# A change to a kernel

A Trainium2 kernel in raw Bass. Each change is traced through the code before it is run; then its result is given, and at the end why.

## The inputs

From the reference program:

~~~python
D_MODEL = 1024
BATCH = 1
SEQ = 512
DEPTH = 1
N_META = 16
BLOCK = 128
META_PAD = BLOCK - N_META
HEAD_DIM = 64
SB_HEADS = (D_MODEL // 2) // HEAD_DIM
RWKV_HEADS = (D_MODEL // 2) // HEAD_DIM
SB_WIDTH = SB_HEADS * HEAD_DIM
RWKV_WIDTH = RWKV_HEADS * HEAD_DIM
MIX_WIDTH = SB_WIDTH + RWKV_WIDTH
D_FF = 2816
W_LORA = 32
A_LORA = 32
G_LORA = 96
N_RWKV_COLS = 3 * RWKV_WIDTH + W_LORA + A_LORA + G_LORA
IN_COLS = 3 * SB_WIDTH + N_RWKV_COLS
RMS_EPS = 1e-6
LNX_EPS = 64e-5
GRID_W = 64
A_HEADS = 4
B_HEADS = 8
NA_ROWS_MAX = 8
NA_COLS = 16
C_HEADS = 8
C_KV_HEADS = 2
WINDOW = 128
T5_BUCKETS = 32
T5_MAX_DIST = 128
N_BRANCH = 3
BRANCH_W = 512
A_COLS = 3 * A_HEADS * 2 * HEAD_DIM
B_COLS = 3 * B_HEADS * HEAD_DIM
C_COLS = (C_HEADS + 2 * C_KV_HEADS) * HEAD_DIM
IN_COLS_2 = A_COLS + B_COLS + C_COLS
EPS = 1e-6
NEG = -1e30
_drawn_inputs = setup_inputs
def setup_inputs(seed=0):
    out = dict(first_inputs(seed))
    for name, value in second_inputs(seed + 1).items():
        if name != "x":
            out[name + "_2"] = value
    return out
def setup_inputs(seed=0):
    import zlib
    import numpy as np
    out = dict(_drawn_inputs(seed))
    spreads = {}
    factors = {'ffn1_norm': 4.651,
     'mix_norm': 2.909,
     'rwkv_w_up': 3.522,
     'rwkv_k_k': 20.167,
     'rwkv_k_a': 2.77,
     'rwkv_lnx_w': 21.291,
     'rwkv_lnx_b': 21.362,
     'ffn2_norm': 6.824,
     'lambda_q2_2': 4.614,
     'lambda_k2_2': 175.288,
     'subln_gain_2': 2.885,
     'sink_logits_2': 66.333,
     'norm_ffn2_2': 3.049}
    for name, (base, spread) in spreads.items():
        noise = np.random.default_rng([zlib.crc32(name.encode()), seed]).standard_normal(out[name].shape)
        drawn = base * np.exp(spread * noise) if base else spread * noise
        out[name] = __import__('jax').numpy.asarray(drawn.astype(out[name].dtype))
    for name, factor in factors.items():
        out[name] = (out[name] * factor).astype(out[name].dtype)
    return out
~~~

## The kernel

This version passes the check below. Parts that the changes do not touch are left out, as marked.

~~~python
import itertools
import math
from contextlib import ExitStack
import numpy as np
import concourse.bass as bass
from concourse import mybir
F32 = mybir.dt.float32
F32R = mybir.dt.float32r
ALU = mybir.AluOpType
ACT = mybir.ActivationFunctionType
AX = mybir.AxisListType
D = 1024
DT = D // 128
NM, SEQ = 16, 512
L = NM + SEQ
# ... lines 16 to 18 left out
HD = 64
# ... lines 20 to 23 left out
CH = 64
# ... lines 25 to 42 left out
LP = FRONT + L
VECS = {}
def _vec_columns():
    at = 0
# ... lines 47 to 105 left out
    steps = [("p", 0, 1), ("p", 0, 5), ("p", 0, 2), ("root", 0, 0), ("p", 0, 6)]
# ... lines 107 to 113 left out
    last = FT - 1
# ... lines 115 to 127 left out
    last = downs(2)
# ... lines 129 to 143 left out
        self.done, ring, steps = {}, [], 0
# ... lines 145 to 157 left out
        self.items, self.at, self.half, self.freed = [], {}, [], []
        pairs, last = [], 0
# ... lines 160 to 185 left out
        self.loads, self.slot, self.loaded, self.wait, self.width = [], {}, {}, {}, {}
        free = {x: (0, None) for x in range(NR)}
# ... lines 188 to 250 left out
        self.engine, self.sems, self.passed = engine, sems, {}
    def wait_ge(self, name, value):
        if value > self.passed.get(name, 0):
            self.passed[name] = value
            self.engine.wait_ge(self.sems[name], value + GOES_ON.get(name, ("", 0))[1])
def taken_in_turn(takes, slots):
    at = {}
    for i, (name, _) in enumerate(takes):
        at[name] = (i % slots, takes[i - slots][1] if i >= slots else ("load", 0))
    return at
def pairs_in_turn(takes, released, first=0):
    at = {}
    for i, (name, end) in enumerate(takes):
        pair = (first + i) % 4
        at[name] = (pair, (released[2 * pair], released[2 * pair + 1]))
# ... lines 266 to 341 left out
def build(nc, dram, out):
    ctx = ExitStack()
    with ctx:
        S = {name: ctx.enter_context(nc.semaphore("s_" + name)) for name in SEMAPHORES}
# ... lines 346 to 357 left out
        X, at = place("X", 0, DT, L)
        WR, at = place("WR", at, NR, SLOT)
        WH, at = place("WH", at, NSPLIT, SLOT, dtype=F32R)
        WL, at = place("WL", at, NSPLIT, SLOT, dtype=F32R)
        CST, at = place("CST", at, NCONST)
        VEC, at = place("VEC", at, NVEC)
        RT, at = place("RT", at, L)
        TMP, at = place("TMP", at, 4, L)
        SM, at = place("SM", at, 64)
        ENDS, at = place("ENDS", at, 4, 1 + SEQ // CH)
# ... lines 368 to 370 left out
        NHI, at = place("NHI", at, DT, L, dtype=F32R)
        NLO, at = place("NLO", at, DT, L, dtype=F32R)
        FREE = at
        ACC_2, _ = place("ACC_2", total_cols // 8 * 8 - 2 * L, L)
        ACC, _ = place("ACC", (total_cols - L) // 8 * 8, L)
        OPH, at = place("OPH", AT_N, 6, 4, HALF, dtype=F32R)
        OPL, at = place("OPL", at, 6, 4, HALF, dtype=F32R)
        HH_A, at = place("HH_A", at, HS // 2, L, dtype=F32R)
        FILLER, _ = place("FILLER", at, 512)
        HL_A, at = place("HL_A", at, HS // 2, L, dtype=F32R)
        T4H, at = place("T4H", at, 4, HALF, dtype=F32R)
        WH_LAST, at = place("WH_LAST", at, 512, dtype=F32R)
        WL_LAST, at = place("WL_LAST", at, 512, dtype=F32R)
        assert at <= FREE + 16 * L + 5 * SEQ
        HH_B, at = place("HH_B", FREE + 16 * L + 5 * SEQ, HS // 2, L, dtype=F32R)
        HL_B, at = place("HL_B", at, HS // 2, L, dtype=F32R)
        TMPU, at = place("TMPU", at, 2, L)
        META, at = place("META", at, 2, DT, NM)
        FOLD, at = place("FOLD", at, 24)
        T14, at = place("T14", FREE + 22 * L + 10 * SEQ, 4, HALF)
        G12, at = place("G12", at, 2, HALF)
        T2F, at = place("T2F", at, 4, HALF)
        T3F, at = place("T3F", at, 4, HALF)
        WR_MORE, _ = place("WR_MORE", at - 8 * HALF, NX, SLOT)
        SUMS, at = place("SUMS", at, 4, 512)
        T4L, at = place("T4L", at, 4, HALF, dtype=F32R)
        NEGS, at = place("NEGS", at, 4, 8)
        assert at <= total_cols // 8 * 8 - 2 * L
        PS = ctx.enter_context(nc.psum_tensor("PS", [128, 8, 512], F32))
        bias_rows = nc.dram_tensor("bias_rows", [2, 12, NREL], F32).ap()
        KEEP = FREE + DT * L
        Y_S, at = place("Y_S", FREE - 192, 4, L)
        AT_KAPPA = at
        assert AT_KAPPA + 4 * LP == KEEP
        QK, at = place("QK", KEEP, 8, L)
        V, AT_RKV = place("V", at, 5, 512)
        GAP = AT_RKV - AT_KAPPA
        CHANNELS, _ = place("CHANNELS", AT_KAPPA, 2 * GAP)
        BOTH = CHANNELS.rearrange("p (w n) -> p w n", w=2)
        AREA = CHANNELS[:, GAP:GAP + 12 * LP].rearrange("p (a n) -> p a n", a=12)
        KAPPA = CHANNELS[:, 0:4 * LP].rearrange("p (a n) -> p a n", a=4)
        RHO, BETA, VV = AREA[:, 0:4, :], AREA[:, 4:8, :], AREA[:, 8:12, :]
        WA, at = place("WA", AT_RKV + 12 * LP, L)
        XG, AFTER_XG = place("XG", at, L)
        RAW, at_t = place("RAW", AFTER_XG, 2, L + 1)
        AFTER, _ = place("AFTER", AFTER_XG, 1792)
        BONUS, AFTER_BONUS = place("BONUS", AFTER_XG, 4, L)
        CHI, AT_END = place("CHI", AFTER_BONUS, 4, LP)
        KAPPA_T, BETA_T, RHO_T, CHI_T, VV_T = (t[:, :, FRONT:LP] for t in (KAPPA, BETA, RHO, CHI, VV))
        LORA, at = place("LORA", AT_END, 2, 512)
        KROOT, at = place("KROOT", at, HALF)
        assert at <= total_cols
        T_EVEN, at = place("T_EVEN", FREE, 3, L)
        assert at <= AT_KAPPA
        T_LAST, at = place("T_LAST", at_t, L)
        assert at <= AFTER_BONUS
        WORK = [(T_EVEN[:, 0, :], T_EVEN[:, 1, :], T_EVEN[:, 2, :]), (TMP[:, 2, :], TMP[:, 3, :], T_LAST)]
        KEEPS, at = place("KEEPS", AT_N, 4, 1344)
        PROD, at = place("PROD", at, 1344)
        assert at <= FREE - 192
        RENEW, at = place("RENEW", AT_END, 1344)
        assert at <= total_cols
        TURNED = [TMP.rearrange("p a n -> p (a n)")[:, 0:1792], AFTER]
        LORA_G, at = place("LORA_G", AT_END, 512)
        SMALL_1, at = place("SMALL_1", at, 768)
        assert at <= total_cols
        chunk_homes, chunk_turned = [], []
# ... lines 438 to 449 left out
        at = chunk_home(0, AT_N, None)
        at = chunk_home(1, at, SMALL_1)
        at = chunk_home(2, at, flat_tmp[:, 0:768])
        assert at <= FREE - 192
        at = chunk_home(3, KEEP, flat_tmp[:, 768:1536])
        RS, SA = (flat_tmp[:, 1536 + 256 * i:1792 + 256 * i].rearrange("p (a n) -> p a n", a=4) for i in range(2))
        ST, at = place("ST", at, 2, 4, HD)
        STT, at = place("STT", at, 4, HD)
        BCV4, at = place("BCV4", at, 3, 4, HD)
        chunk_turned.append(BCV4)
        Y_R, _ = place("Y_R", AT_RKV - 4 * L, 4, L)
        assert at <= AT_RKV - 4 * L
        CEN, at = place("CEN", AFTER_BONUS, 4, L)
        HROOT, at = place("HROOT", at, 128)
        assert at <= AT_END
        YHI, _ = place("YHI", KEEP, DT, L, dtype=F32R)
        YLO, _ = place("YLO", AT_RKV, DT, L, dtype=F32R)
        QK2, at = place("QK2", FREE, 22, L)
        VA, at = place("VA", at, 5, 512)
        VB, at = place("VB", at, 5, 512)
        VC, AFTER_V = place("VC", at, 5, 128)
        ROWS, at = place("ROWS", AFTER_V, 2, NREL)
        HOT, at = place("HOT", at, NREL)
        TAB, at = place("TAB", at, 12)
        WIN, at = place("WIN", at, NREL)
        YL, at = place("YL", AFTER_V, 8, SEQ, dtype=F32R)
        VT, _ = place("VT", AFTER_V + 8 * SEQ - 64, 4, L)
        OA, at = place("OA", at, 16, 128)
        VMB, at = place("VMB", at, 6, 128)
        STAT, at = place("STAT", at, 6, 5, 2)
        NSINK, at = place("NSINK", at, NH)
        NORMS, at = place("NORMS", at, 4, 16)
        SQUARED, at = place("SQUARED", at, 128)
        assert at <= total_cols
        flat = TMP.rearrange("p a n -> p (a n)")
        VBO = flat[:, 0:1536].rearrange("p (a n) -> p a n", a=3)
        VCT = TMP[:, 3, :]
        YH, at = place("YH", FREE, 12, SEQ, dtype=F32R)
        MH, at = place("MH", at, DT, SEQ, dtype=F32R)
        ML_FIRST, _ = place("ML_FIRST", at, 2, SEQ, dtype=F32R)
        YL_C, at = place("YL_C", FREE + 22 * L, 4, SEQ, dtype=F32R)
        ML_REST, at = place("ML_REST", at, DT - 2, SEQ, dtype=F32R)
        ML = [ML_FIRST[:, m, :] if m < 2 else ML_REST[:, m - 2, :] for m in range(DT)]
        assert at <= AFTER_V - 640
        P, at = place("P", AT_N, 6, L)
        PT, at = place("PT", at, 2, 896)
        HANK, at = place("HANK", at, 2, 912)
# ... lines 497 to 499 left out
        def cst(name, rows=128, cols=128):
            return CST[0:rows, CONSTS[name]:CONSTS[name] + cols]
# ... lines 502 to 981 left out
        def pe_square_sums(e, q, f, src, k, opens=False):
# ... lines 983 to 986 left out
            for t in ((4, 3) if f == 2 else (s,)):
# ... lines 988 to 994 left out
                for i, a, n in tiles_in(R):
                    last = e.matmul(at[:, i:i + 1], data[:, a:a + 128], cst("ones", 128, 1), start=opens, stop=k == DT - 1,
                                    skip_group_check=True)
# ... lines 998 to 1229 left out
        def dve_second_tile(e, q, f, n):
# ... lines 1231 to 1234 left out
            for x in range(2):
                src = PS[:, du_bank(n, 4), 0:wide(R)] if x == 0 else half_of(u if n % 2 else t, R, 1)
# ... lines 1237 to 1345 left out
        def pe_end(e, q):
            _, free = pair_of["down", 3, 2, DT - 1]
# ... lines 1348 to 1394 left out
        def pe_values(e, q, name, cols):
            per = SLOT // cols
            taken = [pair_of[name, x] for x in range(3)]
# ... lines 1398 to 1412 left out
        def act_values(e, q, name, cols, dst, s, done, between=None):
# ... lines 1414 to 1420 left out
            for t, (a, n) in enumerate(TOK):
                pair, _ = pair_of[name, t // 2]
# ... lines 1423 to 1429 left out
        def dve_grid_head(e, q, name, i, at, by):
            pair, _ = pair_of["head", "qk2", i]
# ... lines 1432 to 1566 left out
        def dve_shift(e, q, j, unit):
            name, i = unit
            if name == "in_wag":
                rows, mu, dst = ((64, vec("mu_wa", 0, 0, 64), WA[0:64, :]), (96, vec("mu_g", 0, 0, 96), XG[0:96, :]))[i]
            else:
                rows, mu, dst = 128, vec("mu", i), (RHO_T, CHI_T, VV_T)[i // 4][:, i % 4, :]
# ... lines 1573 to 1700 left out
        def pe_breaking(e, q):
            q.wait_ge("v_out", 5)
            for kind, p, x, y in sb_order:
# ... lines 1704 to 1728 left out
                if kind == "v":
# ... lines 1730 to 1736 left out
                    for n, t, at, o, w in pieces:
                        for half in range(2):
                            h = 2 * p + half
                            last = e.matmul(PS[HD * half:HD * half + HD, 7, o:o + w], V[0:n, t, h * HD:(h + 1) * HD],
                                            TURNED[half][0:n, at:at + w], start=t == 0, stop=t == 4,
                                            skip_group_check=True)
                    last.then_inc(S["sb_val"], 1)
        def act_breaking(e, q):
            for name, made in ("chi", 4), ("rho", 4), ("beta", 4), ("kappa", 8):
                q.wait_ge(name, made)
            for kind, p, x, y in sb_order:
# ... lines 1748 to 1755 left out
                if kind == "t":
# ... lines 1757 to 1761 left out
                    e.activation(TURNED[x][0:rows, at:at + w], PS[0:rows, 4 + n % 3, 0:w],
                                 ACT.Copy).then_inc(S["sb_pt"], 1)
        def dve_breaking(e, q):
# ... lines 1765 to 1767 left out
            def copied(p):
                q.wait_ge("sb_val", p + 1)
                e.tensor_copy(Y_S[:, p, NM:L], PS[:, 7, 0:SEQ]).then_inc(S["sb_copy"], 1)
            for h in range(NH):
# ... lines 1772 to 1774 left out
                e.tensor_tensor_scan(PROD[:, ::-1], KEEPS[:, h % 4, ::-1], RENEW[:, ::-1], 0.0, ALU.mult,
                                     ALU.add).then_inc(S["sb_scan"], 1)
# ... lines 1777 to 1783 left out
        def pool_breaking(e, q):
# ... lines 1785 to 1787 left out
            for k, at in enumerate((143, 415, 943, 1343)):
                q.wait_ge("sb_ends", k + 1)
                e.memset(RENEW[:, at:at + 1], 1.0).then_inc(S["sb_ends"], 1)
            q.wait_ge("sb_z", 24)
            e.memset(ST[:, 0], 0.0).then_inc(S["cleared"], 1)
# ... lines 1793 to 1832 stand in the diff
            return m.unsqueeze(1).broadcast_to([128, 4, CH * n])
        heads_in_turn = [(p, slice(HD * half, HD * half + HD), slice(HD - HD * half, 2 * HD - HD * half))
                         for p in range(4) for half in range(2)]
        def wide_of_pairs(t):
            return t.rearrange("p a w n -> p a (w n)")
        def pe_rwkv(e, q):
            q.wait_ge("beta", 4)
            q.wait_ge("kappa", 8)
            q.wait_ge("ends", 4)
            q.wait_ge("chi", 4)
# ... lines 1843 to 1877 stand in the diff
                                    last = e.matmul(PS[HD:128, bank, at:at + 64], src[HD:128, p, tok],
# ... lines 1879 to 1967 stand in the diff
            for c, k in mixed_order:
                NB, XC, TU, LT, PM, VH = chunk_homes[c % 4]
                BCV = chunk_turned[c % 5]
                if k == 1:
                    if c == 0:
                        for g in range(2):
                            q.wait_ge("turned", g + 1)
# ... lines 1975 to 1990 stand in the diff
                if 3 <= k < 13 and k % 2 == 1:
                    x = (k - 3) // 2
                    q.wait_ge("half", pm_at[c, x])
                    e.activation(PM, four(chunk_bank["half", c, x][0]), ACT.Copy).then_inc(S["pm"], 1)
                if k == 14:
                    q.wait_ge("solved", c + 1)
                    q.wait_ge("outs", c - 1)
                    e.activation(SA, four(chunk_bank["solve", c][0]), ACT.Copy, scale=-1.0).then_inc(S["sa"], 1)
# ... lines 1999 to 2016 stand in the diff
                    mask = CST[:, CHUNK["first_t"]:CHUNK["first_t"] + 2 * CH].rearrange("p (w n) -> p w n", w=2)
                    bank = chunk_bank["tus", c][0]
                    e.tensor_tensor(TU, PS[:, bank:bank + 2, 0:256].rearrange("p w (a n) -> p w a n", a=4),
                                    mask.unsqueeze(2).broadcast_to([128, 2, 4, CH]), ALU.mult).then_inc(S["t1"], 1)
                    q.wait_ge("t1", c + 1)
                    ident = CST[:, CHUNK["ident"]:CHUNK["ident"] + CH].unsqueeze(1).broadcast_to([128, 8, CH])
                    both = TU.rearrange("p w a n -> p (w a) n")
                    e.tensor_tensor(both, both, ident, ALU.add).then_inc(S["tu"], 1)
                if 3 <= k < 13 and k % 2 == 0:
                    x = (k - 4) // 2
                    bank = chunk_bank["corner", c, x][0]
                    q.wait_ge("corner", tu_at[c, x + 1] - sum(1 for (c2, y), n in tu_at.items()
                                                              if y == 0 and n < tu_at[c, x + 1]))
                    if x < 4:
                        both = TU.rearrange("p w a n -> p w (a n)")
                        e.tensor_tensor(both, both, PS[:, bank:bank + 2, 0:256], ALU.add).then_inc(S["tu"], 1)
                    else:
                        e.tensor_tensor(TU[:, 1], TU[:, 1], four(bank + 1), ALU.add).then_inc(S["tu"], 1)
# ... lines 2035 to 2041 stand in the diff
                if k == 13:
# ... lines 2043 to 2051 stand in the diff
                                    ALU.mult).then_inc(S["state"], 1)
        def pool_rwkv(e, q):
            q.wait_ge("rho", 4)
            for c, k in mixed_order:
                NB, XC, TU, LT, PM, VH = chunk_homes[c % 4]
                BCV = chunk_turned[c % 5]
                if 3 <= k < 13 and k % 2 == 1:
                    x = (k - 3) // 2
                    q.wait_ge("nb", c + 1)
                    q.wait_ge("half", pm_at[c, x - 1] if x else 0)
                    q.wait_ge("lt", pm_at[c, x] - 1)
                    e.tensor_tensor(LT, NB[:, :, 0], chunk_const(f"level_{LEVELS[x]}"), ALU.mult).then_inc(S["lt"], 1)
# ... lines 2064 to 2067 left out
        def pe_out_part(e, q, m, k, first):
# ... lines 2069 to 2072 left out
            hi, lo = YHI[:, k, NM:L], YLO[:, k, NM:L]
            o = PS[:, out_bank("w_out", m), :]
            e.matmul(o, wh, hi, start=first, stop=False, skip_group_check=True)
            e.matmul(o, wh, lo, start=False, stop=False, skip_group_check=True)
# ... lines 2077 to 2083 stand in the diff
            for c in range(4):
                q.wait_ge("csq", c + 1)
                for a in range(4):
                    last = e.matmul(PS[32 * a:32 * a + 32, SUM_BANK, 0:128], cst("head_of")[:, 32 * c:32 * c + 32],
# ... lines 2088 to 2093 left out
            for c in range(4):
                for a in range(4):
                    rows = slice(32 * a, 32 * a + 8)
                    last = e.matmul(PS[:, CEN_BANK[a], 128 * c:128 * c + 128], cst(f"of_head_{c}")[rows, :],
                                    HROOT[rows, :], start=c == 0, stop=True, skip_group_check=True)
# ... lines 2099 to 2101 left out
            for c in range(4):
# ... lines 2103 to 2107 left out
                        pe_out_part(e, q, 2, k, k == 0)
                if c >= 2:
                    q.wait_ge("fin", c - 1)
                e.matmul(PS[:, GATE_BANK[c], :], LORA_G[0:96, 128 * c:128 * c + 128], XG[0:96, NM:L], start=True,
# ... lines 2112 to 2118 stand in the diff
            for c in range(4):
                e.activation(CEN[:, c, NM:L], PS[:, CEN_BANK[c], :], ACT.Copy, scale=vec("lnx_w", c)).then_inc(S["mean"], 1)
            q.wait_ge("m2", 1)
            e.activation(HROOT, PS[:, SUM_BANK, 0:128], ACT.Sqrt, bias=EPSV[:, 1:2], scale=1.0 / HD).then_inc(S["sdev"], 1)
            for c in range(4):
                q.wait_ge("fin", c + 1)
                e.activation(YHI[:, 4 + c, NM:L], Y_R[:, c, NM:L], ACT.Copy).then_inc(S["y_hi"], 1)
# ... lines 2126 to 2132 stand in the diff
                e.tensor_tensor(YLO[:, k, NM:L], Y_S[:, k, NM:L], YHI[:, k, NM:L].bitcast(F32),
                                ALU.subtract).then_inc(S["y_lo"], 1)
            q.wait_ge("sdev", 1)
            e.reciprocal(HROOT, HROOT).then_inc(S["srec"], 1)
# ... lines 2137 to 2140 left out
            def finish(c):
                q.wait_ge("nt1", c + 1)
                q.wait_ge("bonus", c + 1)
                e.scalar_tensor_tensor(out=CEN[:, c, NM:L], in0=CEN[:, c, NM:L], scalar=vec("lnx_b", c),
                                       in1=BONUS[:, c, NM:L], op0=ALU.add, op1=ALU.add).then_inc(S["nt2"], 1)
                q.wait_ge("nt2", c + 1)
                q.wait_ge("gated", c + 1)
                e.tensor_tensor(Y_R[:, c, NM:L], CEN[:, c, NM:L], PS[:, GATE_BANK[c], :], ALU.mult).then_inc(S["fin"], 1)
            def rest(c):
                q.wait_ge("y_hi", 4 + c + 1)
                e.tensor_tensor(YLO[:, 4 + c, NM:L], Y_R[:, c, NM:L], YHI[:, 4 + c, NM:L].bitcast(F32),
# ... lines 2152 to 2232 left out
        def act_project_2(e, q):
            for i, name in enumerate(heads_2):
# ... lines 2235 to 2242 left out
                if i == 20:
                    for t, cols in enumerate(grid_tiles):
                        n = cols.stop - cols.start
                        dst = VB[0:n, t, :] if t < 5 else VBO[:, t - 5, :]
# ... lines 2247 to 2250 left out
                if i == C_LAST:
                    pair, _ = pair_of["c_t",]
# ... lines 2253 to 2580 left out
        def sync_strip(e, q, kind, h):
# ... lines 2582 to 2589 left out
            for row, head, first, dims, at, n in pieces:
                src = bass.AP(tensor=bias_rows.tensor, offset=(row * 12 + head) * NREL + first, ap=[[1, 128]] + dims)
                dst = HANK[:, s % 2, at:at + n]
                if len(dims) == 2:
                    dst = dst.rearrange("p (a b) -> p a b", b=dims[1][1])
# ... lines 2595 to 2899 left out
~~~

## The check

Each version is built for the chip and then run in the instruction-level simulator with its race detector on. The run must end, and the outputs must be finite and agree with the reference within bounds. A version can fail by a data race, a semaphore race, a deadlock, NaN or inf, wrong values, a read of memory that it has not written, or a refusal by the build. The simulator fills memory that was never written with NaN and refuses most reads of bytes that still belong to an earlier tile.

## Change 1, to the kernel above

~~~diff
--- before.py
+++ after.py
@@ -1793,40 +1793,48 @@
             q.wait_ge("sb_scan", 8)
             e.dma_start(LORA_G[0:96, :], dram["g_up"]).then_inc(S["gate_up"], 16)
         mixed_order = [(c, r - 4 * c) for r in range(4 * 8 + 16) for c in range(9) if 0 <= r - 4 * c < 16]
+        TURNED_AT = {1: 2, 2: 0, 3: 1}
         def turned_out(c, g):
-            return "bcv", 2 + 6 * c + (2 * g + 2 if c < 8 else g + 1)
+            at = (1, 2, 0)[g]
+            return "bcv", 2 + 6 * c + (2 * at + 2 if c < 8 else at + 1)
+        GROWTH_BANK = 3
         chunk_takes, two_takes, tu_at = [], [], {}
         pm_at, tus = {}, 0
-        for c, k in mixed_order:
-            if k == 0:
-                chunk_takes += [(("nb", c), ("nb", c + 1)), (("xc", c), ("xc", c + 1))]
-            if k == 1:
-                tus += 1
-                tu_at[c, 0] = tus
-                two_takes.append((("tus", c), ("t1", c + 1)))
-                if c == 0:
-                    chunk_takes += [(("first", g), ("bcv", g + 1)) for g in range(2)]
-                chunk_takes += [(("tr", c, g), turned_out(c, g)) for g in range(3)]
-            if k == 2:
-                chunk_takes.append((("xv", c), ("vh", c + 1)))
-            if 3 <= k < 13 and k % 2 == 1:
-                pm_at[c, (k - 3) // 2] = len(pm_at) + 1
-                chunk_takes.append((("half", c, (k - 3) // 2), ("pm", len(pm_at))))
-            if 3 <= k < 13 and k % 2 == 0:
-                tus += 1
-                tu_at[c, (k - 2) // 2] = tus
-                two_takes.append((("corner", c, (k - 4) // 2), ("tu", tus)))
-            if k == 12 and 2 <= c < 6:
-                chunk_takes.append((("bs", c - 2), ("bonus", c - 1)))
-            if k == 13:
-                chunk_takes.append((("ks", c), ("rs", c + 1)))
-            if k == 14:
-                chunk_takes.append((("solve", c), ("sa", c + 1)))
-            if k == 15:
-                chunk_takes += [(("update", c), ("grown", c + 1))]
-                if c > 0:
-                    chunk_takes += [(("outs", c), ("yb", c))]
-        chunk_bank = taken_in_turn(chunk_takes, 4)
+        for r in range(4 * 8 + 16):
+            steps = {k: (r - k) // 4 for k in range(r % 4, 16, 4) if 0 <= r - k < 36}
+            for k in sorted(steps, reverse=True):
+                c = steps[k]
+                if k == 13:
+                    chunk_takes.append((("ks", c), ("rs", c + 1)))
+                if k == 14:
+                    chunk_takes.append((("solve", c), ("sa", c + 1)))
+                    if 2 in steps:
+                        chunk_takes.append((("xc", steps[2]), ("xc", steps[2] + 1)))
+                if 3 <= k < 13 and k % 2 == 1:
+                    pm_at[c, (k - 3) // 2] = len(pm_at) + 1
+                    chunk_takes.append((("half", c, (k - 3) // 2), ("pm", len(pm_at))))
+                if 3 <= k < 13 and k % 2 == 0:
+                    tus += 1
+                    tu_at[c, (k - 2) // 2] = tus
+                    two_takes.append((("corner", c, (k - 4) // 2), ("tu", tus)))
+                if k == 0:
+                    chunk_takes.append((("nb", c), ("nb", c + 1)))
+                if k == 0 and 4 in steps or k == 4 and 0 not in steps:
+                    chunk_takes.append((("xv", steps[4]), ("vh", steps[4] + 1)))
+                if k == 1:
+                    tus += 1
+                    tu_at[c, 0] = tus
+                    two_takes.append((("tus", c), ("t1", c + 1)))
+                    if c == 0:
+                        chunk_takes += [(("first", g), ("bcv", g + 1)) for g in range(2)]
+                if k == 2 and 14 not in steps:
+                    chunk_takes.append((("xc", c), ("xc", c + 1)))
+                if k in TURNED_AT:
+                    chunk_takes.append((("tr", c, TURNED_AT[k]), turned_out(c, TURNED_AT[k])))
+                if k == 3 and 2 <= steps.get(11, 0) < 6:
+                    c = steps[11]
+                    chunk_takes.append((("bs", c - 2), ("bonus", c - 1)))
+        chunk_bank = taken_in_turn(chunk_takes, 3)
         chunk_bank.update({name: (4 + 2 * i, free) for name, (i, free) in taken_in_turn(two_takes, 2).items()})
         def chunk_const(name, n=1):
             m = CST[:, CHUNK[name]:CHUNK[name] + CH * n]
@@ -1843,35 +1851,107 @@
             q.wait_ge("rho", 4)
             q.wait_ge("cleared", 4)
             q.wait_ge("sb_keep", 24)
-            for c, k in mixed_order:
-                NB, XC, TU, LT, PM, VH = chunk_homes[c % 4]
+            def tokens_of(c):
+                return slice(CH * c, CH * c + CH)
+            def taken(*name):
+                bank, free = chunk_bank[name]
+                q.wait_ge(*free)
+                return bank
+            def half_ready(c, x):
+                q.wait_ge("lt", pm_at[c, x])
+                q.wait_ge("tu", tu_at[c, x])
+                return taken("half", c, x)
+            def half_product(c, bank, p, f, u):
+                TU, LT = chunk_homes[c % 4][2:4]
+                return e.matmul(PS[u, bank, 64 * p:64 * p + 64], LT[f, p], TU[f, 0, p], start=p == 0, stop=True,
+                                skip_group_check=True)
+            def scores_product(c, bank, left, p, f):
+                return e.matmul(PS[f, bank, 128 * p:128 * p + 128].rearrange("p (w n) -> p w n", w=2),
+                                left[f, p, tokens_of(c)], BOTH[f, :, LP * p + CH * c:LP * p + CH * c + CH],
+                                start=p == 0, stop=True, skip_group_check=True)
+            def growth_product(c, x, p, f):
                 BCV = chunk_turned[c % 5]
-                tok = slice(CH * c, CH * c + CH)
-                S0 = ST[:, c % 2]
-                if k == 0:
-                    for name, left, sem in (("nb", BETA, "scored"), ("xc", CHI, "scored")):
-                        bank, free = chunk_bank[name, c]
-                        q.wait_ge(*free)
-                        for p, f, u in heads_in_turn:
-                            last = e.matmul(PS[f, bank, 128 * p:128 * p + 128].rearrange("p (w n) -> p w n", w=2),
-                                            left[f, p, tok], BOTH[f, :, LP * p + CH * c:LP * p + CH * c + CH],
-                                            start=p == 0, stop=True, skip_group_check=True)
-                        last.then_inc(S[sem], 1)
-                if k == 1:
-                    bank, free = chunk_bank["tus", c]
-                    q.wait_ge("sb_pt", 32)
-                    q.wait_ge("sb_copy", 4)
-                    q.wait_ge(*free)
-                    for w in range(2):
-                        for p, f, u in heads_in_turn:
-                            left, right, o = (KAPPA, BETA, f) if w == 0 else (BETA, KAPPA, u)
-                            last = e.matmul(PS[o, bank + w, 64 * p:64 * p + 64], left[f, p, tok], right[f, p, tok],
-                                            start=p == 0, stop=True, skip_group_check=True)
-                    last.then_inc(S["fscored"], 1)
+                left, right = ((BCV[f, 1, p], BCV[f, 2, p]), (BCV[f, 0, p], SA[f, p]))[x]
+                return e.matmul(PS[f, GROWTH_BANK, 64 * p:64 * p + 64], left, right, start=x == 0 and p == 0,
+                                stop=x == 1, skip_group_check=True)
+            def outs_product(c, x, p, f):
+                NB, XC = chunk_homes[c % 4][0:2]
+                left, right = ((ST[f, c % 2, p], RHO[f, p, tokens_of(c)]), (chunk_turned[c % 5][f, 2, p], XC[f, p, 1]),
+                               (SA[f, p], NB[f, p, 1]))[x]
+                return e.matmul(PS[f, GROWTH_BANK, 256 + 64 * p:320 + 64 * p], left, right,
+                                start=c == 8 and x == 0 and p == 0, stop=x == 2, skip_group_check=True)
+            def corner(c, x):
+                TU, _, PM = chunk_homes[c % 4][2:5]
+                q.wait_ge("pm", pm_at[c, x])
+                bank = taken("corner", c, x)
+                for p, f, u in heads_in_turn:
+                    if x < 4:
+                        e.matmul(PS[f, bank, 64 * p:64 * p + 64], TU[u, 1, p], PM[u, p], start=p == 0,
+                                 stop=True, skip_group_check=True)
+                    last = e.matmul(PS[u, bank + 1, 64 * p:64 * p + 64], PM[u, p], TU[u, 1, p], start=p == 0,
+                                    stop=True, skip_group_check=True)
+                last.then_inc(S["corner"], 1)
+            def turn(c, g):
+                bank = taken("tr", c, g)
+                width = 2 * CH if c < 8 else CH
+                for p in range(4):
+                    last = e.transpose(PS[0:width, bank, 128 * p:128 * p + 128],
+                                       (BETA, CHI, VV)[g][:, p, CH * c:CH * c + width], cst("ident"))
+                last.then_inc(S["turned"], 1)
+            def with_scores(steps):
+                if 12 in steps:
+                    corner(steps[12], 4)
+                if 8 in steps:
+                    corner(steps[8], 2)
+                if 4 in steps:
+                    corner(steps[4], 0)
+                new, old = steps.get(0), steps.get(4)
+                if new is not None:
+                    bank = taken("nb", new)
+                if old is not None:
+                    q.wait_ge("xc", old + 1)
+                    q.wait_ge(*turned_out(old, 2))
+                    values_bank = taken("xv", old)
+                for p, f, u in heads_in_turn:
+                    if new is not None:
+                        scored = scores_product(new, bank, BETA, p, f)
+                    if old is not None:
+                        seen = e.matmul(PS[u, values_bank, 64 * p:64 * p + 64], chunk_homes[old % 4][1][f, p, 0],
+                                        chunk_turned[old % 5][f, 2, p], start=p == 0, stop=True, skip_group_check=True)
+                if new is not None:
+                    scored.then_inc(S["scored"], 1)
+                if old is not None:
+                    seen.then_inc(S["xv"], 1)
+            def with_state(steps):
+                late = steps.get(13)
+                if late is not None:
+                    q.wait_ge("state", late)
+                    bank = taken("ks", late)
+                    q.wait_ge("grown", min(late, 1))
+                    q.wait_ge("yb", max(late - 1, 0))
+                    for p, f, u in heads_in_turn:
+                        kept = e.matmul(PS[u, bank, 64 * p:64 * p + 64], KAPPA[f, p, tokens_of(late)],
+                                        ST[f, late % 2, p], start=p == 0, stop=True, skip_group_check=True)
+                        if late < 8:
+                            growth_product(late, 0, p, f)
+                    kept.then_inc(S["ks"], 1)
+                for k, x in (9, 0), (5, 1):
+                    c = steps.get(k)
+                    if c is not None:
+                        bank = half_ready(c, (k - 3) // 2)
+                    for p, f, u in heads_in_turn:
+                        if c is not None:
+                            halved = half_product(c, bank, p, f, u)
+                        if late:
+                            outs_product(late, x, p, f)
+                    if c is not None:
+                        halved.then_inc(S["half"], 1)
+                c = steps.get(1)
+                if c is not None:
+                    tok = tokens_of(c)
                     if c == 0:
                         for g, parts in enumerate(((BETA, CHI), (VV,))):
-                            bank, free = chunk_bank["first", g]
-                            q.wait_ge(*free)
+                            bank = taken("first", g)
                             for w, src in enumerate(parts):
                                 for p in range(4):
                                     at = 256 * w + 64 * p
@@ -1879,89 +1959,84 @@
                                                     CST[HD:128, CHUNK["ident"]:CHUNK["ident"] + HD],
                                                     start=p == w == 0, stop=True, skip_group_check=True)
                             last.then_inc(S["turned"], 1)
-                    width = 2 * CH if c < 8 else CH
-                    for g, src in enumerate((BETA, CHI, VV)):
-                        bank, free = chunk_bank["tr", c, g]
-                        q.wait_ge(*free)
-                        for p in range(4):
-                            last = e.transpose(PS[0:width, bank, 128 * p:128 * p + 128],
-                                               src[:, p, CH * c:CH * c + width], cst("ident"))
-                        last.then_inc(S["turned"], 1)
-                if k == 2:
-                    bank, free = chunk_bank["xv", c]
-                    q.wait_ge("xc", c + 1)
-                    q.wait_ge(*turned_out(c, 2))
-                    q.wait_ge(*free)
+                    q.wait_ge("sb_pt", 32)
+                    q.wait_ge("sb_copy", 4)
+                    bank = taken("tus", c)
                     for p, f, u in heads_in_turn:
-                        last = e.matmul(PS[u, bank, 64 * p:64 * p + 64], XC[f, p, 0], BCV[f, 2, p], start=p == 0,
-                                        stop=True, skip_group_check=True)
-                    last.then_inc(S["xv"], 1)
-                if 3 <= k < 13 and k % 2 == 1:
-                    x = (k - 3) // 2
-                    bank, free = chunk_bank["half", c, x]
-                    q.wait_ge("lt", pm_at[c, x])
-                    q.wait_ge("tu", tu_at[c, x])
-                    q.wait_ge(*free)
+                        e.matmul(PS[f, bank, 64 * p:64 * p + 64], KAPPA[f, p, tok], BETA[f, p, tok],
+                                 start=p == 0, stop=True, skip_group_check=True)
+                        last = e.matmul(PS[u, bank + 1, 64 * p:64 * p + 64], BETA[f, p, tok], KAPPA[f, p, tok],
+                                        start=p == 0, stop=True, skip_group_check=True)
+                    last.then_inc(S["fscored"], 1)
+                    turn(c, 2)
+            def with_solve(steps):
+                late, new = steps.get(14), steps.get(2)
+                if late is not None:
+                    q.wait_ge("rs", late + 1)
+                    q.wait_ge("tu", tu_at[late, 5])
+                    solve_bank = taken("solve", late)
+                if new is not None:
+                    bank = taken("xc", new)
+                for p, f, u in heads_in_turn:
+                    if late is not None:
+                        solved = e.matmul(PS[f, solve_bank, 64 * p:64 * p + 64], chunk_homes[late % 4][2][u, 1, p],
+                                          RS[u, p], start=p == 0, stop=True, skip_group_check=True)
+                    if new is not None:
+                        scored = scores_product(new, bank, CHI, p, f)
+                if late is not None:
+                    solved.then_inc(S["solved"], 1)
+                if new is not None:
+                    scored.then_inc(S["scored"], 1)
+                if 10 in steps:
+                    corner(steps[10], 3)
+                if 6 in steps:
+                    corner(steps[6], 1)
+                if new is not None:
+                    turn(new, 0)
+            def with_growth(steps):
+                late = steps.get(15)
+                if late is not None:
+                    q.wait_ge("sa", late + 1)
+                c = steps.get(11)
+                if c is not None:
+                    bank = half_ready(c, 4)
+                for p, f, u in heads_in_turn:
+                    if c is not None:
+                        halved = half_product(c, bank, p, f, u)
+                    if late is not None and late < 8:
+                        grown = growth_product(late, 1, p, f)
+                if c is not None:
+                    halved.then_inc(S["half"], 1)
+                if late is not None and late < 8:
+                    grown.then_inc(S["updated"], 1)
+                c = steps.get(7)
+                if c is not None:
+                    bank = half_ready(c, 2)
+                for p, f, u in heads_in_turn:
+                    if c is not None:
+                        halved = half_product(c, bank, p, f, u)
+                    if late:
+                        seen = outs_product(late, 2, p, f)
+                if c is not None:
+                    halved.then_inc(S["half"], 1)
+                if late:
+                    seen.then_inc(S["outs"], 1)
+                c = steps.get(3)
+                if c is not None:
+                    bank = half_ready(c, 0)
                     for p, f, u in heads_in_turn:
-                        last = e.matmul(PS[u, bank, 64 * p:64 * p + 64], LT[f, p], TU[f, 0, p], start=p == 0,
-                                        stop=True, skip_group_check=True)
-                    last.then_inc(S["half"], 1)
-                if 3 <= k < 13 and k % 2 == 0:
-                    x = (k - 4) // 2
-                    bank, free = chunk_bank["corner", c, x]
-                    q.wait_ge("pm", pm_at[c, x])
-                    q.wait_ge(*free)
-                    for p, f, u in heads_in_turn:
-                        if x < 4:
-                            e.matmul(PS[f, bank, 64 * p:64 * p + 64], TU[u, 1, p], PM[u, p], start=p == 0,
-                                     stop=True, skip_group_check=True)
-                        last = e.matmul(PS[u, bank + 1, 64 * p:64 * p + 64], PM[u, p], TU[u, 1, p], start=p == 0,
-                                        stop=True, skip_group_check=True)
-                    last.then_inc(S["corner"], 1)
-                if k == 12 and 2 <= c < 6:
-                    bank, free = chunk_bank["bs", c - 2]
-                    q.wait_ge("rk", c - 1)
-                    q.wait_ge(*free)
-                    e.matmul(PS[:, bank, 0:SEQ], cst("pair_ones"), BONUS[:, c - 2, NM:L], start=True,
-                             stop=True).then_inc(S["rkb"], 1)
-                if k == 13:
-                    bank, free = chunk_bank["ks", c]
-                    q.wait_ge("state", c)
-                    q.wait_ge(*free)
-                    for p, f, u in heads_in_turn:
-                        last = e.matmul(PS[u, bank, 64 * p:64 * p + 64], KAPPA[f, p, tok], S0[f, p], start=p == 0,
-                                        stop=True, skip_group_check=True)
-                    last.then_inc(S["ks"], 1)
-                if k == 14:
-                    bank, free = chunk_bank["solve", c]
-                    q.wait_ge("rs", c + 1)
-                    q.wait_ge("tu", tu_at[c, 5])
-                    q.wait_ge(*free)
-                    for p, f, u in heads_in_turn:
-                        last = e.matmul(PS[f, bank, 64 * p:64 * p + 64], TU[u, 1, p], RS[u, p], start=p == 0,
-                                        stop=True, skip_group_check=True)
-                    last.then_inc(S["solved"], 1)
-                if k == 15:
-                    bank, free = chunk_bank["update", c]
-                    q.wait_ge(*free)
-                    for p, f, u in heads_in_turn:
-                        e.matmul(PS[f, bank, 64 * p:64 * p + 64], BCV[f, 1, p], BCV[f, 2, p], start=p == 0,
-                                 stop=False, skip_group_check=True)
-                    q.wait_ge("sa", c + 1)
-                    for p, f, u in heads_in_turn:
-                        last = e.matmul(PS[f, bank, 64 * p:64 * p + 64], BCV[f, 0, p], SA[f, p], start=False,
-                                        stop=True, skip_group_check=True)
-                    last.then_inc(S["updated"], 1)
-                    if c > 0:
-                        bank, free = chunk_bank["outs", c]
-                        q.wait_ge(*free)
-                        for w in range(3):
-                            for p, f, u in heads_in_turn:
-                                left, right = ((S0[f, p], RHO[f, p, tok]), (BCV[f, 2, p], XC[f, p, 1]),
-                                               (SA[f, p], NB[f, p, 1]))[w]
-                                last = e.matmul(PS[f, bank, 64 * p:64 * p + 64], left, right, start=p == w == 0,
-                                                stop=w == 2, skip_group_check=True)
-                        last.then_inc(S["outs"], 1)
+                        halved = half_product(c, bank, p, f, u)
+                    halved.then_inc(S["half"], 1)
+                    turn(c, 1)
+                    c = steps.get(11, 0)
+                    if 2 <= c < 6:
+                        bank = taken("bs", c - 2)
+                        q.wait_ge("rk", c - 1)
+                        e.matmul(PS[:, bank, 0:SEQ], cst("pair_ones"), BONUS[:, c - 2, NM:L], start=True,
+                                 stop=True).then_inc(S["rkb"], 1)
+            for r in range(4 * 8 + 16):
+                steps = {k: (r - k) // 4 for k in range(r % 4, 16, 4) if 0 <= r - k < 36}
+                (with_scores, with_state, with_solve, with_growth)[r % 4](steps)
         def four(bank, w=64):
             return PS[:, bank, 0:4 * w].rearrange("p (a n) -> p a n", a=4)
         def act_rwkv(e, q):
@@ -1975,16 +2050,17 @@
                             at = BCV[HD:128, 2 * g:2 * g + 2 - g].rearrange("p w a n -> p (w a n)")
                             e.activation(at, PS[HD:128, chunk_bank["first", g][0], 0:512 - 256 * g],
                                          ACT.Copy).then_inc(S["bcv"], 1)
-                    for g in range(3):
-                        turned = four(chunk_bank["tr", c, g][0], 128)
-                        q.wait_ge("turned", 2 + 3 * c + g + 1)
-                        q.wait_ge("updated", c - 3)
-                        q.wait_ge("outs", c - 4)
-                        e.activation(BCV[0:HD, g], turned[0:HD, :, 0:HD], ACT.Copy).then_inc(S["bcv"], 1)
-                        if c < 8:
-                            e.activation(chunk_turned[(c + 1) % 5][HD:128, g], turned[HD:128, :, HD:128],
-                                         ACT.Copy).then_inc(S["bcv"], 1)
-                if k == 2:
+                if k in TURNED_AT:
+                    g = TURNED_AT[k]
+                    turned = four(chunk_bank["tr", c, g][0], 128)
+                    q.wait_ge("turned", 2 + 3 * c + k)
+                    q.wait_ge("updated", c - 3)
+                    q.wait_ge("outs", c - 4)
+                    e.activation(BCV[0:HD, g], turned[0:HD, :, 0:HD], ACT.Copy).then_inc(S["bcv"], 1)
+                    if c < 8:
+                        e.activation(chunk_turned[(c + 1) % 5][HD:128, g], turned[HD:128, :, HD:128],
+                                     ACT.Copy).then_inc(S["bcv"], 1)
+                if k == 4:
                     q.wait_ge("xv", c + 1)
                     q.wait_ge("rs", c - 3)
                     e.activation(VH, four(chunk_bank["xv", c][0]), ACT.Copy).then_inc(S["vh"], 1)
@@ -1999,18 +2075,20 @@
                 if k == 15 and c > 0:
                     t0 = NM + CH * (c - 1)
                     q.wait_ge("outs", c)
-                    e.activation(Y_R[:, :, t0:t0 + CH], four(chunk_bank["outs", c][0]), ACT.Copy).then_inc(S["yb"], 1)
+                    q.wait_ge("grown", min(c + 1, 8))
+                    e.activation(Y_R[:, :, t0:t0 + CH], PS[:, GROWTH_BANK, 256:512].rearrange("p (a n) -> p a n", a=4),
+                                 ACT.Copy).then_inc(S["yb"], 1)
         def dve_rwkv(e, q):
             for c, k in mixed_order:
                 NB, XC, TU, LT, PM, VH = chunk_homes[c % 4]
                 BCV = chunk_turned[c % 5]
-                if k == 0:
-                    for w, (name, dst, mask) in enumerate((("nb", NB, "neg_strict"), ("xc", XC, "strict"))):
-                        q.wait_ge("scored", 2 * c + w + 1)
-                        q.wait_ge("outs", c - 4)
-                        q.wait_ge("lt", pm_at[c - 4, 4] if c >= 4 else 0)
-                        e.tensor_tensor(wide_of_pairs(dst), four(chunk_bank[name, c][0], 128), chunk_const(mask, 2),
-                                        ALU.mult).then_inc(S[name], 1)
+                if k in (0, 2):
+                    name, dst, mask = (("nb", NB, "neg_strict"), ("xc", XC, "strict"))[k // 2]
+                    q.wait_ge("scored", 2 * c + k // 2 + 1)
+                    q.wait_ge("outs", c - 4)
+                    q.wait_ge("lt", pm_at[c - 4, 4] if c >= 4 else 0)
+                    e.tensor_tensor(wide_of_pairs(dst), four(chunk_bank[name, c][0], 128), chunk_const(mask, 2),
+                                    ALU.mult).then_inc(S[name], 1)
                 if k == 1:
                     q.wait_ge("fscored", c + 1)
                     q.wait_ge("solved", c - 3)
@@ -2035,7 +2113,7 @@
                 if k == 9 and 2 <= c < 6:
                     e.scalar_tensor_tensor(out=BONUS[:, c - 2, NM:L], in0=RHO_T[:, c - 2, NM:L], scalar=vec("r_k", c - 2),
                                            in1=CHI_T[:, c - 2, NM:L], op0=ALU.mult, op1=ALU.mult).then_inc(S["rk"], 1)
-                if k == 12 and 2 <= c < 6:
+                if k == 11 and 2 <= c < 6:
                     q.wait_ge("rkb", c - 1)
                     e.tensor_tensor(BONUS[:, c - 2, NM:L], VV_T[:, c - 2, NM:L], PS[:, chunk_bank["bs", c - 2][0], 0:SEQ],
                                     ALU.mult).then_inc(S["bonus"], 1)
@@ -2043,9 +2121,9 @@
                     q.wait_ge("ks", c + 1)
                     q.wait_ge("vh", c + 1)
                     e.tensor_tensor(RS, four(chunk_bank["ks", c][0]), VH, ALU.add).then_inc(S["rs"], 1)
-                if k == 15:
+                if k == 15 and c < 8:
                     q.wait_ge("updated", c + 1)
-                    e.tensor_tensor(STT, four(chunk_bank["update", c][0]), ST[:, c % 2], ALU.add).then_inc(S["grown"], 1)
+                    e.tensor_tensor(STT, four(GROWTH_BANK), ST[:, c % 2], ALU.add).then_inc(S["grown"], 1)
                     q.wait_ge("grown", c + 1)
                     q.wait_ge("outs", c - 1)
                     e.tensor_tensor(ST[:, 1 - c % 2], STT, ENDS[:, :, c:c + 1].broadcast_to([128, 4, HD]),
@@ -2077,7 +2155,7 @@
             return e.matmul(o, wl, hi, start=False, stop=k == DT - 1, skip_group_check=True)
         def pe_head_norm(e, q):
             q.wait_ge("yb", 8)
-            q.wait_ge("state", 9)
+            q.wait_ge("state", 8)
             for c in range(4):
                 e.matmul(PS[:, CEN_BANK[c], :], cst("center"), Y_R[:, c, NM:L], start=True,
                          stop=True).then_inc(S["m1"], 1)
@@ -2112,7 +2190,7 @@
                          stop=True).then_inc(S["gated"], 1)
         def act_head_norm(e, q):
             act_split(e, q, U["w_out", 2])
-            q.wait_ge("state", 9)
+            q.wait_ge("state", 8)
             for c in range(4):
                 q.wait_ge("m1", c + 1)
                 e.activation(TMP[:, c, NM:L], PS[:, CEN_BANK[c], :], ACT.Square).then_inc(S["csq"], 1)
@@ -2126,7 +2204,7 @@
         def dve_head_norm(e, q):
             dve_split(e, q, U["w_out", 2])
             q.wait_ge("outs", 8)
-            q.wait_ge("state", 9)
+            q.wait_ge("state", 8)
             for k in range(4):
                 e.tensor_copy(YHI[:, k, NM:L], Y_S[:, k, NM:L]).then_inc(S["y_hi"], 1)
                 q.wait_ge("y_hi", k + 1)
~~~

### Trace

1. Hunks in order.
 - Take list: rebuilt round by round, ring cut from 4 banks to 3 (banks 0-2), with `GROWTH_BANK = 3`. The `tr` groups move to k=1,2,3, `xc` to k=2, `xv` to k=4, `bs` to k=11. `update` and `outs` leave the ring.
 - `pe_rwkv`: four round functions interleave chunks. Growth takes bank 3 columns 0:256, outs takes bank 3 columns 256:512.
 - `act_rwkv`: one turn per step, `vh` at k=4, and `yb` reads bank 3 after `outs` and `grown`.
 - `dve_rwkv`: `nb`/`xc` split over k=0 and k=2, `bonus` at k=11, `grown`/`state` only for c<8.
 - Head norm: three `state` waits drop from 9 to 8.

2. Does the take order equal the PE issue order?
 - r%4=0: corners 12, 8, 4 share the two-bank ring in that order, then `nb`, `xv`. `with_scores` matches.
 - r%4=1: `ks`, half 9, half 5, `first` (c=0), `tr` 2. `with_state` matches.
 - r%4=2: `solve`, `xc`, `tr` 0. `with_solve` matches.
 - r%4=3: halves 11, 7, 3, `tr` 1, `bs`. `with_growth` matches.
 - At r=36, k=0 is out and k=4 gives `xv` of chunk 8 through `k == 4 and 0 not in steps`. The list and the queue agree.

3. First slots: nb0→0, first0→1, first1→2, tr2→0, xc0→1, tr0→2, half→0, tr1→1. tr2 waits `nb` 1 and half waits tr2's `bcv`; DVE and ACT produce these from work already issued. In a full round 3, half 11 replaces `solve` (`sa`), half 7 replaces `xc`, half 3 replaces tr0, tr1 replaces half 11 (`pm`), and `bs` replaces half 7. ACT handles k=15, 11, 7, 3 in that order. Its `yb` wait needs `outs`, which PE issues after half 7 without needing any `pm` of that round. No cycle appears in these waits.

4. Counts. `turned` for chunk c at step k is 2+3c+k: chunk 0 gives 3, 4, 5 after the two `first` turns, and chunk 8 gives 27, 28, 29. `turned_out` maps group 2 to the first position, so chunk 0 group 2 is `bcv` 4 and group 1 is 8; chunk 8 group 2 is 51. `pm_at` and `tu_at` count in descending k within a round, the order of `mixed_order` on ACT, DVE and Pool. These values hold.

5. Moved reads. `xv` at k=4 waits `q.wait_ge("xc", old + 1)` and group 2's `bcv`. Growth x=0 at k=13 reads `BCV[f, 1, p]` without naming `bcv`. Is it written? tr1's ring slot is reused within three takes, long before k=13, and `taken` waits on its `bcv` value. `ST` is covered by `q.wait_ge("state", late)`. `SA` is covered by `q.wait_ge("sa", late + 1)`, and its overwrite waits `solved`, completed after the earlier reads because matmuls complete in program order on TensorE.

6. Accumulation flags in bank 3. The Trainium skill's PSUM page says that a start clears the written bits over the whole bank in the quadrants written.
 - Growth x=0 starts at p=0 for each half and clears both column ranges.
 - Outs for c=1..7 opens with start False, after that clearing, so its first write overwrites and x=1, 2 add.
 - Chunk 0 has no outs. Chunk 8 has no growth, and `start=c == 8 and x == 0 and p == 0` clears for it.
 - Growth x=1 adds, with no start in between. Each head's rows f reach output f, so no two row tiles share a quadrant here. The numbers come out right.

7. Bank 3 between rounds. PE enters k=13 after `state` late and `yb` late-1. For late=2 that is `yb` 1, so ACT has read chunk 1's outs, and `state` 2 implies `grown` 2. ACT's own read has `q.wait_ge("grown", min(c + 1, 8))`, keeping it away from DVE's read in the same bank. This line orders two reads of disjoint columns, so only a bank conflict explains it.

8. Bank 3 inside k=15: is DVE's read of growth ordered against PE's last outs products? Chunk 1, round 19. PE finishes the first loop with `grown.then_inc(S["updated"], 1)`, making `updated` 2. DVE passes `q.wait_ge("updated", c + 1)` and runs `e.tensor_tensor(STT, four(GROWTH_BANK), ST[:, c % 2], ALU.add)`, which reads bank 3, 128 partitions, columns 0:256. PE goes on to the second loop: `seen = outs_product(late, 2, p, f)` writes bank 3, columns 320:384 for p=1, in the same quadrants.
 - Waits of PE in between: `half_ready(c, 2)` for chunk 3 at k=7. `lt` comes from Pool; `tu` for x=2 comes from DVE's k=6 work, a round earlier; the slot is freed by `xc`, also a round earlier. None follows `grown` 2.
 - Waits of DVE before its read: `updated` only. `q.wait_ge("outs", c - 1)` stands after the read and is one chunk behind.
 - The old code had `update` and `outs` in separate ring banks.
 So TensorE's writes and VectorE's read of one bank and quadrant are unordered. That page states that this pair collides even at disjoint columns, and that a guard must go by bank × quadrant. It repeats for chunks 1 to 7; chunk 0 escapes, having no outs.

9. Remaining places. `ST` has its eighth state written for c=7 and chunk 8 reads `ST[:, 0]`; head norm waits `yb` 8 and `state` 8, both reachable. `bs` at k=11 needs `rk` from k=9 of the same chunk, two rounds earlier. Operands stay SBUF inputs into PSUM for PE, and each DVE op has at most one PSUM input. Omitted lines that might wait on a ninth `updated`, `grown` or `state` are not visible.

10. Weighing. Flags, counts and slot order hold, and the values would be right if engines did not meet in a bank. The open pair is step 8: DVE's growth read beside PE's third outs product in bank 3, first in round 19. The columns are disjoint, so detection depends on conflicts being judged by bank, which leaves some chance of passing. The forecast is a PSUM bank conflict reported as a data race.

Verdict before the run: it fails with a data race (chance of passing: 35 in 100).

### Result

The version failed with a data race.

~~~text
PsumBankConflict: PSUM bank conflict (core 0): PE WRITE(PS) and the earlier DVE READ(PS) both use PSUM bank 3, partitions 0-31, and nothing orders them: the earlier instruction is DVE instruction #640 and engine PE is only synchronized with DVE instructions through #639.
Prior Instruction I-26872 : DVE TensorTensor wait:S[s_updated]>=2 out=[dt.float32@STT_121_set:[[256, 128], [1, 256]]] in=[dt.float32@PS_set+1536:[[4096, 128], [1, 256]], dt.float32@ST_120_set+256:[[512, 128], [1, 256]]] op=AluOpType.add  update:S[s_grown]++1
Current Instruction I-11142 :  PE Matmult out=[dt.float32@PS_set+1792:[[4096, 64], [1, 64]]] in=[dt.float32@NB1_108_set+64:[[512, 64], [1, 64]], dt.float32@TMP_56_set+1792:[[2112, 64], [1, 64]]] start_tensor_calc=False stop_tensor_calc=True tile_size=(64, 64) tile_position=(0, 0) 
~~~

## Trying a fix

Step 8 found this fault. DVE #640 is chunk 0 or 1's `STT` add; its `s_updated`>=2 makes it chunk 1, reading `PS_set+1536`, bank 3. PE writes `PS_set+1792`, the third outs product at p=0. DVE has to wait for `outs` of its own chunk; chunks 1 to 7 share the line.

~~~diff
--- before.py
+++ after.py
@@ -2124,4 +2124,5 @@
                 if k == 15 and c < 8:
                     q.wait_ge("updated", c + 1)
+                    q.wait_ge("outs", c)
                     e.tensor_tensor(STT, four(GROWTH_BANK), ST[:, c % 2], ALU.add).then_inc(S["grown"], 1)
                     q.wait_ge("grown", c + 1)
~~~

`outs` reaches c with chunk c's last bank 3 write, and the next write waits `state` c+1, which follows the add. ACT still waits `grown`. The new wait could deadlock only if PE needed DVE's k=15 first; the k=7 half needs `tu` and a slot freed in earlier rounds, and `lt` from Pool. The main risk is a left-out line that counts on a ninth `updated`, `grown` or `state`, or another fault hidden so far. Chance of passing: 84 in 100.

The patched version passed the check.

The run confirms the added `outs` wait under the checker, race detector included; the patched version was not run on a chip. It cures the fault by ordering the two uses of bank 3 and keeps the shared bank and the interleaving. What it gives up is the overlap of DVE's `STT` add with PE's k=7 half and third outs products. The later `q.wait_ge("outs", c - 1)` is now redundant. No other place to mend shows.

## Why change 1 failed

The rule comes from the Trainium skill's PSUM page: two engines on one bank and quadrant must be ordered, even at disjoint columns. Before the change, `update` and `outs` were consecutive takes of a four-bank ring, so the two of one chunk never shared a bank, and each slot's next user waited for its reader. On a chip, overlap in time would be harmful: that page gives `PSUM_COLLISION`, status 1004 and mostly wrong read data for this pair. No chip run is shown (not run).

The trace in hindsight. Step 8 decided it, and its points on the waits of PE and DVE hold. Its example product was p=1 at columns 320:384; the message caught p=0 at 256:320, in the same loop. Step 10's doubt, that detection "depends on conflicts being judged by bank", is settled: the checker objected at disjoint columns. Step 9's doubt about omitted lines waiting for a ninth `updated`, `grown` or `state` is eased, since the patched version passed.

To carry over. When a change puts two accumulators into one PSUM bank, check every evacuation of one against the matmuls still to be issued for the other: each write to the same bank and quadrant must be ordered before the read or after it, whatever columns it touches. Either the reader waits for the write, as here, or the write waits for the reader.
